# A change to a kernel

A Trainium2 kernel in raw Bass. Each change is traced through the code before it is run; then its result is given, and at the end why.

## The inputs

From the reference program:

~~~python
D_MODEL = 1024
BATCH = 1
SEQ = 512
DEPTH = 2
GRID_W = 64
CTX_LEN = 256
MIX_WIDTH = D_MODEL
NA_HEADS = 6
NA_HEAD_DIM = 64
NA_WIDTH = NA_HEADS * NA_HEAD_DIM
NA_WIN_H = 8
NA_WIN_W = 16
NA_QBLOCK = 16
NA_STRIP = NA_QBLOCK + NA_WIN_W
DIFF_HEADS = 4
DIFF_QK_DIM = 48
DIFF_V_DIM = 2 * DIFF_QK_DIM
DIFF_WIDTH = DIFF_HEADS * DIFF_V_DIM
DIFF_QBLOCK = 128
ROPE_BASE = 10000.0
CONV_WIDTH = MIX_WIDTH - NA_WIDTH - DIFF_WIDTH
CONV_TAPS = 31
COL_SPLITS = (NA_WIDTH, NA_WIDTH, DIFF_WIDTH, DIFF_WIDTH,
              NA_WIDTH, NA_WIDTH, DIFF_WIDTH, DIFF_WIDTH,
              CONV_WIDTH, CONV_WIDTH, CONV_WIDTH)
IN_COLS = 4 * NA_WIDTH + 4 * DIFF_WIDTH + 3 * CONV_WIDTH
EPS = 1e-6
NEG_INF = -1e30
CHUNK = 64
NORM_EPS = 1e-6
FFN_HALF = 0.5
D_FF = 2816
A_HEAD_DIM = 64
A_WIDTH = D_MODEL // 2
A_HEADS = A_WIDTH // A_HEAD_DIM
W_LORA = 64
A_LORA = 64
G_LORA = 128
GN_EPS = 64e-5
A_PROJ = 3 * A_WIDTH + W_LORA + A_LORA + G_LORA
B_WIDTH = D_MODEL // 2
B_BLOCKS = 8
def setup_inputs(seed=0):
    out = dict(first_inputs(seed))
    for name, value in second_inputs(seed + 1).items():
        if name != "x":
            out[name + "_2"] = value
    return out
def setup_inputs(seed=0):
    import zlib
    import numpy as np
    out = dict(_drawn_inputs(seed))
    spreads = {}
    factors = {'na_rpb': 8.0,
     'diff_lq1': 3.847,
     'diff_lk1': 3.18,
     'conv_b': 3.907,
     'conv_ln_b': 6.978,
     'l0_k_k_2': 34.151,
     'l0_k_a_2': 4.872,
     'l0_lnx_b_2': 5.23,
     'l0_gate_a_b_2': 8.0,
     'l0_gate_x_b_2': 8.0,
     'l0_ffn2_post_g_2': 3.397,
     'l1_ffn1_post_g_2': 3.596,
     'l1_ffn2_pre_g_2': 3.256,
     'l1_ffn2_post_g_2': 4.622,
     'l1_mix_post_g_2': 3.031}
    for name, (base, spread) in spreads.items():
        noise = np.random.default_rng([zlib.crc32(name.encode()), seed]).standard_normal(out[name].shape)
        drawn = base * np.exp(spread * noise) if base else spread * noise
        out[name] = __import__('jax').numpy.asarray(drawn.astype(out[name].dtype))
    for name, factor in factors.items():
        out[name] = (out[name] * factor).astype(out[name].dtype)
    return out
~~~

## The kernel

This version passes the check below. Parts that the changes do not touch are left out, as marked.

~~~python
import math
from contextlib import ExitStack
import numpy as np
import concourse.bass as bass
from concourse import mybir
P = 128
D = 1024
DT = D // P
T = 512
TC = 256
TA = T + TC
DEPTH = 2
# ... lines 13 to 16 left out
DF_HEADS, DF_QK = 4, 48
# ... lines 18 to 21 left out
PAD = TAPS // 2
# ... lines 23 to 27 left out
A_W = 512
RW_HEADS = 8
HD = 64
CH = 128
NCH = T // CH
LEVELS = [1, 2, 4, 8, 16, 32, 64]
SB_HEADS = 16
EPS = 1e-6
GN_EPS = 64e-5
# ... lines 37 to 43 left out
def column_table():
# ... lines 45 to 51 left out
        names += [(f + "_pre", 8), (f + "_post", 8)]
    names += [("mu", 14), ("w0", 4), ("a0", 4), ("k_k", 4), ("k_a", 4), ("r_k", 4), ("lnx_g", 4),
              ("lnx_b", 4), ("rconv_w", 16), ("rconv_b", 4), ("ga_b", 4), ("gx_b", 4), ("lam", 4)]
    at, out = 0, {}
    for name, n in names:
        out[name] = (at, n)
        at += n
    return out, at
# ... lines 60 to 66 stand in the diff
def weight_order():
    def groups(l, gs, ctx):
        for g in gs:
            for m in range(4 if g in (2, 6, 7) else 3):
                yield (f"w_in{l}", IN_PIECE[g][m], True)
    for l in range(DEPTH):
        if l == 0:
            for c in range(24):
                yield (f"w_mod{l}", c, False)
        yield from groups(l, NA_GROUPS, l == 0)
        yield from groups(l, LATE_GROUPS, l == 0)
        if l == 0:
            for c in range(24):
                yield ("w_mod1", c, False)
        for c in range(16):
            yield (f"w_out{l}", c, True)
    for name in ("l0_ffn1", "mix0", "l0_ffn2", "l1_ffn1", "mix1", "l1_ffn2"):
        if name == "mix0":
            for c in range(22):
                yield ("l0_w_in", c, True)
            for c in range(8):
                yield ("l0_w_out", c, True)
# ... lines 89 to 105 left out
class Engine:
    def __init__(self, sem):
        self.sem, self.count, self.items, self.reached = sem, 0, [], {}
    def wait(self, after):
        for tok in after:
            if tok is None:
                continue
            sem, value = tok
            if self.reached.get(id(sem), 0) < value:
                self.reached[id(sem)] = value
                self.items.append(lambda e, s=sem, v=value: e.wait_ge(s, v))
    def do(self, fn, after=(), signal=True):
        self.wait(after)
        if signal:
            self.count += 1
            self.items.append(lambda e: fn(e).then_inc(self.sem, 1))
            return (self.sem, self.count)
        self.items.append(fn)
        return None
# ... lines 125 to 127 left out
    def dma(self, out, in_, queue, after=()):
        self.wait(after)
        queue[1] += 16
        s = queue[0]
        self.items.append(lambda e: e.dma_start(out, in_).then_inc(s, 16))
        return (s, queue[1])
# ... lines 134 to 138 left out
        self.buffers, self.n, self.left = buffers, 0, [()] * len(buffers)
    def take(self):
        held = 0
        while self.left[self.n % len(self.buffers)] is None:
            self.n += 1
            held += 1
            assert held < len(self.buffers), "every buffer is held"
        i = self.n % len(self.buffers)
        self.n += 1
        free, self.left[i] = self.left[i], None
        return i, self.buffers[i], list(free)
    def leave(self, i, *tokens):
        self.left[i] = tokens
    def free(self):
        return self.left[self.n % len(self.buffers)] is not None
def build(nc, ins, out_dram, upto=None, probe_dram=None):
# ... lines 155 to 158 left out
    ADD, SUB, MUL, MAX, MIN = ALU.add, ALU.subtract, ALU.mult, ALU.max, ALU.min
    ctx = ExitStack()
    with ctx:
# ... lines 162 to 171 left out
        h_at = nc.sbuf_base
# ... lines 173 to 176 left out
        banks = Ring([pairs[i // 2][:, 512 * (i % 2):512 * (i % 2) + 512] for i in range(8)])
        pe, dve, act, pool, sp = (Engine(sem(n)) for n in ("s_pe", "s_dve", "s_act", "s_pool", "s_sp"))
        raws, splits = Ring(raw_sb), Ring(split_sb)
        raw_q = [[sem(f"s_raw{i}"), 0] for i in range(N_RAW)]
        const_q, par_q, x_q, out_q, gate_q, lora_q, level_q = (
            [sem(n), 0] for n in ("s_const", "s_par", "s_x", "s_out", "s_gate", "s_lora", "s_levels"))
        rpb_q = [[sem(f"s_rpb{i}"), 0] for i in range(2)]
        def C(name, rows=P):
            at, n = CONSTS[name]
            return const[0:rows, at:at + n]
        def col(name, i=0, n=1, rows=P, base=0):
            at = COLUMNS[name][0] + i
            return par[base:base + rows, at:at + n]
        ident, ones, head_ones = C("ident"), C("ones"), C("head_ones")
        class Area:
            made = 0
            def __init__(self, at=None, size=WORK):
                self.at = work_at if at is None else at
                self.end = (h_at + 4 * 2 * DT * TA) if at is not None and at < work_at else work_at + 4 * WORK
            def take(self, *shape, dtype=f32):
                Area.made += 1
                t = nc.alloc_sbuf_tensor_at(f"area{Area.made}", [P, *shape], dtype, offset=self.at)
                self.at += 4 * int(np.prod(shape))
                self.at += -self.at % 32
                assert self.at <= self.end, (self.at - self.end) / 4
                return t[tuple(slice(None) for _ in range(len(shape) + 1))]
# ... lines 203 to 205 left out
        def fence():
            ends = [e.last for e in (pe, dve, act, pool)]
            for e in (dve, act, pool):
                e.wait(ends)
            return ends
# ... lines 211 to 214 left out
        for e in (dve, act, pool, pe):
            e.wait(loaded)
        order = list(weight_order())
        at = {"dma": 0, "split": 0, "use": 0}
# ... lines 219 to 250 left out
        def mm(out, lhsT, rhs, first, last, after=(), signal=None):
            signal = last if signal is None else signal
            return pe.do(lambda e: e.matmul(out, lhsT, rhs, start=first, stop=last, skip_group_check=True),
                         after, signal)
        def mm3(out, w_hi, w_lo, z_hi, z_lo, first, last, after=(), signal=None):
# ... lines 256 to 262 left out
        def tt(e, out, a, b, op, after=()):
            return e.do(lambda g: g.tensor_tensor(out, a, b, op), after)
        def ts(e, out, a, s1, op0, s2=None, op1=None, after=()):
            if op1 is None:
                return e.do(lambda g: g.tensor_scalar(out, a, s1, None, op0), after)
            return e.do(lambda g: g.tensor_scalar(out, a, s1, s2, op0, op1), after)
        def stt(out, a, s, b, op0, op1, after=()):
            return dve.do(lambda g: g.scalar_tensor_tensor(out, a, s, b, op0, op1), after)
        def copy(e, out, a, after=()):
            if e is act:
                return act.do(lambda g: g.activation(out, a, ACT.Copy), after)
            return e.do(lambda g: g.tensor_copy(out, a), after)
        def fn(out, a, f, after=(), scale=1.0, bias=None, accum=None):
            kw = {}
            if bias is not None:
                kw["bias"] = bias
            if accum is not None:
                kw["accum_out"] = accum
            return act.do(lambda g: g.activation(out, a, f, scale=scale, **kw), after)
        def memset(e, out, v, after=()):
            return e.do(lambda g: g.memset(out, v), after)
        def recip(out, a, after=()):
            return dve.do(lambda g: g.reciprocal(out, a), after)
# ... lines 286 to 296 left out
        def mean_square(tiles, n, ring, after, rows=P):
# ... lines 298 to 305 left out
        def rstd_of(out, i, bank, t_mm, n, n_feat, after=(), rows=P, eps=0):
            eps_ap = const[0:rows, CONSTS["eps"][0] + eps:CONSTS["eps"][0] + eps + 1]
            t = fn(out, bank[0:rows, 0:n], ACT.Sqrt, after=[t_mm] + list(after), scale=1.0 / n_feat, bias=eps_ap)
            banks.leave(i, t)
            return recip(out, out, after=[t])
# ... lines 311 to 383 left out
        def split_into(hi, lo, src, after, e_hi=None, e_lo=None):
            t_hi = copy(e_hi or act, hi, src, after=after)
            return [t_hi, tt(e_lo or pool, lo, src, hi.bitcast(f32), SUB, after=[t_hi] + list(after))]
        def project_out(names_of, k_tiles, total, y, sq, after, add=False, last=True):
# ... lines 388 to 425 left out
        def transpose(out, in_, after=(), signal=False):
            k = in_.shape[0]
            return pe.do(lambda e: e.transpose(out, in_, ident[0:k, 0:k]), after, signal)
        def modulation(l, area, filler=None):
# ... lines 430 to 551 left out
        def late_stage(l, total, area, mix, h, h_ready, mod_area):
# ... lines 553 to 627 left out
            def fill(n):
                for _ in range(n):
                    next(taps, None)
# ... lines 631 to 682 left out
            for (c0, c1) in spans(total):
# ... lines 684 to 686 left out
                for m in range(2):
                    tm = mm(bank[:, 0:w], ones, y[:, m, at_:at_ + w], m == 0, m == 1, after=[dve.last] + free)
# ... lines 689 to 695 left out
                for m in range(2):
                    yy = y[:, m, at_:at_ + w]
                    t1 = stt(yy, yy, col(f"ln_g{l}", m), rs[:, 0:w], MUL, MUL, after=[t])
                    t1 = fn(yy, yy, ACT.Silu, after=[t1], bias=col(f"ln_b{l}", m))
                    tt(dve, mix[:, 7 + m, c0:c1], yy, mix[:, 7 + m, c0:c1], MUL, after=[t1])
        def first_layer(l, total, x_toks):
# ... lines 702 to 717 left out
            ends = fence()
            h_area = Area(h_at)
# ... lines 720 to 727 left out
            sq = Ring([area.take(T) for _ in range(2)])
# ... lines 729 to 737 left out
        def ffn(name, f, x_toks):
            ends = fence()
# ... lines 740 to 745 left out
            hi, lo = h
            ends = fence()
# ... lines 748 to 750 left out
            sq = Ring([area.take(T) for _ in range(2)])
            for half in range(2):
                gate = {}
                def consume(m, c0, c1, b, t):
# ... lines 755 to 759 left out
                    r, sg_t, t1 = gate.pop(j)
                    k, a_t, free = act_r.take()
# ... lines 762 to 764 left out
                    t_lo = tt(dve, a_lo[:, j, :], a_t, a_hi[:, j, :].bitcast(f32), SUB, after=[t_hi] + a_free)
# ... lines 766 to 769 left out
                sums = project_out(lambda m: [(name + f"_w_out{half}", 2 * m, FFN_K[0]),
                                              (name + f"_w_out{half}", 2 * m + 1, FFN_K[1])],
                                   [(a_hi[:, k, :], a_lo[:, k, :]) for k in range(n_half)], T, y, sq, [dve.last],
                                   add=(half == 1), last=(half == 1))
            return add_normed(T, lambda j, s: half_g[:, f, j:j + 1], y, sums, Area(mark))
        def even_mixer(x_toks):
            ends = fence()
            h, h_ready = norm(T, lambda j, s: col("l0_mix_pre", j), None, x_toks, ends, Area())
            fence()
            area = Area()
            pa = area.take(14, T + 1)
            mixed = area.take(8, T)
            z = memset(pool, pa[:, :, 0:1], 0.0)
            at_rw = area.at
            tmp = Ring([area.take(T) for _ in range(2)])
            def into_pa(base):
                def go(m, c0, c1, b, t):
                    i = base + m
                    t = copy(act, pa[:, i, 1:T + 1], b, after=[t])
                    r, d, free = tmp.take()
                    t1 = tt(pool, d, pa[:, i, 0:T], pa[:, i, 1:T + 1], SUB, after=[t, z] + free)
                    t2 = stt(pa[:, i, 1:T + 1], d, col("mu", i), pa[:, i, 1:T + 1], MUL, ADD, after=[t1])
                    tmp.leave(r, t2)
                    return t
                return go
            names = [("l0_w_in", c) for c in range(22)]
            project(names[:14], P, h, h_ready, T, into_pa(0))
# ... lines 797 to 806 stand in the diff
            t = fn(c8[:, 0:4], c8[:, 0:4], ACT.Exp, after=[t], scale=-1.0)
            t = fn(c8[:, 0:4], c8[:, 0:4], ACT.Ln, after=[t], bias=ones[:, 0:1])
# ... lines 809 to 921 stand in the diff
            k_area = pa[:, 4:8, 1:T + 1]
# ... lines 923 to 967 stand in the diff
                        b0 = 64 * g
                        t = mm(bank[:, n * P:(n + 1) * P], ar[b0:b0 + 64, 0, n, cs], b_t[b0:b0 + 64, n, cs],
                               True, True, after=free)
                    xs, xts = x_m[:, 4 * g:4 * g + 4, :], xt_m[:, 4 * g:4 * g + 4, :]
# ... lines 972 to 1065 stand in the diff
                banks.leave(i, t)
            ends = fence()
            return out_of_mixer("l0_w_out", mixed, ends, "l0_mix_post", Area(at_rw))
        def out_of_mixer(w_name, z, ends, gain, area):
            h_area = Area(h_at)
            z_hi, z_lo = h_area.take(8, T, dtype=f32r), h_area.take(8, T, dtype=f32r)
            y = h_area.take(DT, T)
            t_in = []
            for k in range(8):
                t_in += split_into(z_hi[:, k, :], z_lo[:, k, :], z[:, k, :], ends, e_lo=dve if k % 2 else pool)
            sq = Ring([area.take(T) for _ in range(2)])
            sums = project_out(lambda m: [(w_name, m, 8)], [(z_hi[:, k, :], z_lo[:, k, :]) for k in range(8)],
                               T, y, sq, t_in)
            return add_normed(T, lambda j, s: col(gain, j), y, sums, area)
        def stick_breaking(x_toks):
            ends = fence()
            h, h_ready = norm(T, lambda j, s: col("l1_mix_pre", j), None, x_toks, ends, Area())
            fence()
            area = Area()
# ... lines 1085 to 1087 left out
            project(names[:16], P, h, h_ready, T, lambda m, c0, c1, b, t:
                    ts(dve, qk[:, m, :], b, HD ** -0.5 if m < 8 else 1.0, MUL, after=[t]))
            project(names[16:], P, h, h_ready, T, to_tokens(v, P, T, vt))
            ready = [act.last, dve.last, pe.last]
            for e in (act, dve, pool):
                e.wait(ready)
# ... lines 1094 to 1101 left out
            def block(tiles, j):
                i, at_ = at_j[j]
# ... lines 1104 to 1108 left out
            def scores(h):
                b0, tile = 64 * (h % 2), h // 2
# ... lines 1111 to 1153 left out
            def values(h):
                i_a, at_t, t_at = heads.pop(h)
                b0 = 64 * (h % 2)
# ... lines 1157 to 1170 left out
            ends = fence()
# ... lines 1172 to 1184 left out
        sp.wait([done])
# ... lines 1186 to 1201 left out
def constants():
    f = np.float32
    out = np.zeros((P, N_CONST), f)
    def put(name, v):
        at, n = CONSTS[name]
        out[:v.shape[0], at:at + n] = v
# ... lines 1208 to 1212 left out
    half = 24
    for b in range(0, 96, half):
# ... lines 1215 to 1217 left out
    put("rot", rot)
    put("half", (np.arange(96) >= DF_QK).astype(f)[:, None])
    put("eps", np.tile(np.array([[EPS, GN_EPS]], f), (P, 1)))
    t = np.arange(T)
    inv = (f(10000.0) ** (-np.arange(0, 24, 2, dtype=f) / f(24))).astype(f)
    cs, sn = np.zeros((96, T), f), np.zeros((96, T), f)
    for q in range(2):
        for part, pos in ((0, t // GRID_W), (1, t % GRID_W)):
            ang = (pos.astype(f)[None, :] * inv[:, None]).astype(f)
            for hh in range(2):
                o = q * 48 + part * 24 + hh * 12
                cs[o:o + 12], sn[o:o + 12] = np.cos(ang), np.sin(ang)
    put("cos", cs)
    put("sin", sn)
    qc = GRID_W - 1 - np.arange(P) % GRID_W
    st = np.clip(qc - WIN_W // 2, 0, GRID_W - WIN_W)
    kc = np.arange(GRID_W)
    ok = (kc[None, :] >= st[:, None]) & (kc[None, :] < st[:, None] + WIN_W)
# ... lines 1236 to 1242 stand in the diff
    return out
def level_mask(n):
    i, j = np.arange(P)[:, None] // n, np.arange(P)[None, :] // n
    m = ((i % 2 == 1) & (j == i - 1)).astype(np.float32)
    return m, m.T
def lay_out(inp):
    f = np.float32
    I = {k: np.asarray(v) for k, v in inp.items()}
# ... lines 1251 to 1254 left out
    def put(name, v, rows=P):
        at, n = COLUMNS[name]
        par[:v.shape[0], at:at + n] = v
    def cols(v):
        return v.reshape(-1, P).T
    for l in range(DEPTH):
        put(f"b_mod{l}", cols(I["b_mod"][l]))
        put(f"g_pre{l}", cols(I["g_pre"][l]))
        put(f"g_post{l}", cols(I["g_post"][l]))
        put(f"subln{l}", I["diff_subln_g"][l][:, None])
        put(f"conv_w{l}", I["conv_w"][l].reshape(TAPS, 2, P).transpose(2, 1, 0).reshape(P, 2 * TAPS))
# ... lines 1266 to 1273 left out
        for g, at in IN_PIECE.items():
# ... lines 1275 to 1296 left out
        for half in range(2):
# ... lines 1298 to 1322 left out
    at = 0
# ... lines 1324 to 1328 left out
def kernel(**inputs):
# ... lines 1330 to 1333 left out
    ins = {n: nc.dram_tensor(f"in_{n}", a.shape, mybir.dt.float32, kind="ExternalInput").ap()
# ... lines 1335 to 1341 left out
~~~

## The check

Each version is built for the chip and then run in the instruction-level simulator with its race detector on. The run must end, and the outputs must be finite and agree with the reference within bounds. A version can fail by a data race, a semaphore race, a deadlock, NaN or inf, wrong values, a read of memory that it has not written, or a refusal by the build. The simulator fills memory that was never written with NaN and refuses most reads of bytes that still belong to an earlier tile.

## Change 1, to the kernel above

~~~diff
--- before.py
+++ after.py
@@ -60,7 +60,7 @@
 COLUMNS, N_COLUMNS = column_table()
 CONSTS, N_CONST = {}, 0
 for _name, _n in (("ident", 128), ("ones", 128), ("head_ones", 128), ("rot", 96), ("half", 1), ("eps", 2),
-                  ("cos", 512), ("sin", 512), ("na_mask", 64), ("upper", 256), ("lower", 128),
+                  ("cos", 512), ("sin", 512), ("na_mask", 64), ("upper", 256), ("pick", 128),
                   ("suffix", 128), ("minus", 128), ("turn", 128)):
     CONSTS[_name] = (N_CONST, _n)
     N_CONST += _n
@@ -797,10 +797,23 @@
             project(names[14:], P, h, h_ready, T,
                     lambda m, c0, c1, b, t: copy(act if m % 2 else dve, mixed[:, m, :], b, after=[t]))
             t_pa = [act.last, dve.last, pool.last]
+            ends = fence()
+            h_area = Area(h_at)
+            ar = h_area.take(2, 4, T)
+            b_t, k_t = h_area.take(4, T), h_area.take(4, T)
+            v_c = h_area.take(A_W)
+            lora = h_area.take(2, T)
+            state, state_mid = h_area.take(4, HD), h_area.take(4, HD)
+            gw = h_area.take(2, 4 * HD)
+            xc, a_t, u_t = (h_area.take(T) for _ in range(3))
+            w2, a2, g2 = lora[0:64, 0, :], lora[64:128, 0, :], lora[:, 1, :]
             area = Area(at_rw)
-            xc, a_t, u_t, tm = area.take(T), area.take(T), area.take(T), area.take(T)
-            gw = area.take(2, 4 * HD)
-            t_gw = sp.dma(gw.rearrange("p a b -> p (a b)"), ins["gate_w"], gate_q, after=t_pa)
+            glo = area.take(T)
+            tot = area.take(4, 3 * NCH)
+            levels = area.take(14, P)
+            tok_l = sp.dma(lora.rearrange("p a b -> p (a b)"), ins["lora"], lora_q, after=ends)
+            t_gw = sp.dma(gw.rearrange("p a b -> p (a b)"), ins["gate_w"], gate_q, after=ends)
+            tok_v = sp.dma(levels.rearrange("p a b -> p (a b)"), ins["levels"], level_q, after=ends)
             lam = col("lam", 0, 4)
             c8 = small[:, C8:C8 + 16]
             t = fn(c8[:, 0:4], lam, ACT.Abs)
@@ -809,113 +822,131 @@
             t1 = ts(dve, c8[:, 4:8], lam, -1.0, MUL, 0.0, MAX)
             t1 = tt(dve, c8[:, 8:12], c8[:, 0:4], c8[:, 4:8], ADD, after=[t, t1])
             t_c8 = ts(dve, c8[:, 12:16], c8[:, 8:12], -8.0, MUL, after=[t1])
+            def rglru(free):
+                tm = pa[:, 13, 1:T + 1]
+                t_end = list(free)
+                for p in range(4):
+                    xb, gb = mixed[:, p, :], mixed[:, 4 + p, :]
+                    t = ts(dve, xc, xb, col("rconv_w", 4 * p + 3), MUL, col("rconv_b", p), ADD, after=t_end)
+                    yield
+                    for k in range(3):
+                        s = 3 - k
+                        t = stt(xc[:, s:T], xb[:, 0:T - s], col("rconv_w", 4 * p + k), xc[:, s:T], MUL, ADD,
+                                after=[t])
+                        yield
+                    outs = []
+                    for g, bias in ((0, "ga_b"), (1, "gx_b")):
+                        i, bank, bfree = banks.take()
+                        for b0 in (0, 64):
+                            tg = mm(bank[b0:b0 + 64, :], gw[b0:b0 + 64, g, p * HD:(p + 1) * HD], xc[b0:b0 + 64],
+                                    True, True, after=[t, t_gw] + bfree)
+                        tg = fn(a_t if g == 0 else u_t, bank[:, :], ACT.Sigmoid, after=[tg] + t_end, bias=col(bias, p))
+                        banks.leave(i, tg)
+                        outs.append(tg)
+                    yield
+                    t1 = ts(dve, a_t, a_t, c8[:, 12 + p:13 + p], MUL, after=outs + [t_c8])
+                    t5 = tt(dve, u_t, u_t, xc, MUL, after=[outs[1]])
+                    t2 = fn(tm, a_t, ACT.Tanh, after=[t1] + t_end, scale=-1.0)
+                    t3 = fn(a_t, a_t, ACT.Exp, after=[t2])
+                    yield
+                    t4 = tt(dve, xb, a_t, a_t, MUL, after=[t3])
+                    yield
+                    t4 = stt(tm, xb, 1.0, tm, ADD, MUL, after=[t4, t2])
+                    t4 = fn(tm, tm, ACT.Sqrt, after=[t4])
+                    yield
+                    t5 = tt(dve, u_t, u_t, tm, MUL, after=[t4, t5])
+                    yield
+                    t5 = dve.do(lambda g_, o=xb, a=a_t, b=u_t: g_.tensor_tensor_scan(o, a, b, 0.0, MUL, ADD),
+                                [t5, t3])
+                    t6 = fn(tm, gb, ACT.Square, after=[t5])
+                    yield
+                    t6 = ts(dve, tm, tm, 0.044715, MUL, 1.0, ADD, after=[t6])
+                    yield
+                    t6 = tt(dve, tm, tm, gb, MUL, after=[t6])
+                    t6 = fn(tm, tm, ACT.Tanh, after=[t6], scale=math.sqrt(2.0 / math.pi))
+                    yield
+                    t6 = stt(tm, tm, 1.0, gb, ADD, MUL, after=[t6])
+                    yield
+                    t6 = stt(gb, tm, 0.5, xb, MUL, MUL, after=[t6])
+                    t_end = [t6]
+                    yield
+            chunk_at = area.at
+            lo, root = area.take(T), area.take(T)
+            wt, at_ = area.take(4, T), area.take(4, T)
+            start = area.take(NCH, CH + 1)
+            decays = [(area.take(NCH, CH + 1), area.take(NCH, CH + 1)) for _ in range(2)]
+            pick = C("pick")
+            t_start = memset(pool, start, 0.0)
+            t_start = memset(pool, start[:, :, 0:1], 1.0, after=[t_start])
+            t_lo = [fn(lo[0:64], pa[0:64, 12, 1:T + 1], ACT.Tanh), copy(act, lo[64:128], pa[64:128, 12, 1:T + 1])]
+            t_glo = fn(glo, pa[:, 13, 1:T + 1], ACT.Sigmoid)
+            t_w, t_a, t_kk, t_sq = [], [], [], []
             for p in range(4):
-                xb = mixed[:, p, :]
-                t = ts(dve, xc, xb, col("rconv_w", 4 * p + 3), MUL, col("rconv_b", p), ADD,
-                       after=t_pa + [act.last, dve.last, pe.last])
-                for k in range(3):
-                    s = 3 - k
-                    t = stt(xc[:, s:T], xb[:, 0:T - s], col("rconv_w", 4 * p + k), xc[:, s:T], MUL, ADD, after=[t])
-                outs = []
-                for g, bias in ((0, "ga_b"), (1, "gx_b")):
-                    i, bank, free = banks.take()
-                    for b0 in (0, 64):
-                        tg = mm(bank[b0:b0 + 64, :], gw[b0:b0 + 64, g, p * HD:(p + 1) * HD], xc[b0:b0 + 64], True, True,
-                                after=[t, t_gw] + free)
-                    dst = a_t if g == 0 else u_t
-                    tg = fn(dst, bank[:, :], ACT.Sigmoid, after=[tg, dve.last], bias=col(bias, p))
-                    banks.leave(i, tg)
-                    outs.append(tg)
-                t1 = ts(dve, a_t, a_t, c8[:, 12 + p:13 + p], MUL, after=outs + [t_c8])
-                t2 = fn(tm, a_t, ACT.Tanh, after=[t1], scale=-1.0)
-                t3 = fn(a_t, a_t, ACT.Exp, after=[t2])
-                t4 = tt(dve, xb, a_t, a_t, MUL, after=[t3])
-                t4 = stt(tm, xb, 1.0, tm, ADD, MUL, after=[t4, t2])
-                t4 = fn(tm, tm, ACT.Sqrt, after=[t4])
-                t5 = tt(dve, u_t, u_t, xc, MUL, after=[outs[1]])
-                t5 = tt(dve, u_t, u_t, tm, MUL, after=[t4, t5])
-                t5 = dve.do(lambda g_, o=xb, a=a_t, b=u_t: g_.tensor_tensor_scan(o, a, b, 0.0, MUL, ADD),
-                            [t5, t3])
-                gb = mixed[:, 4 + p, :]
-                t6 = fn(tm, gb, ACT.Square, after=[t5])
-                t6 = ts(dve, tm, tm, 0.044715, MUL, 1.0, ADD, after=[t6])
-                t6 = tt(dve, tm, tm, gb, MUL, after=[t6])
-                t6 = fn(tm, tm, ACT.Tanh, after=[t6], scale=math.sqrt(2.0 / math.pi))
-                t6 = stt(tm, tm, 1.0, gb, ADD, MUL, after=[t6])
-                t6 = stt(gb, tm, 0.5, xb, MUL, MUL, after=[t6])
-            ends = fence()
-            h_area = Area(h_at)
-            ar = h_area.take(2, 4, T)
-            b_t, k_t = h_area.take(4, T), h_area.take(4, T)
-            v_all = h_area.take(NCH, A_W)
-            lora = h_area.take(2, T)
-            tok_l = sp.dma(lora.rearrange("p a b -> p (a b)"), ins["lora"], lora_q, after=ends)
-            w2, a2, g2 = lora[0:64, 0, :], lora[64:128, 0, :], lora[:, 1, :]
-            def v_tok(c, h):
-                return v_all[:, c, h * HD:(h + 1) * HD]
-            area = Area(at_rw)
-            glo = area.take(T)
-            tot = area.take(4, 2 * NCH)
-            levels = area.take(14, P)
-            tok_v = sp.dma(levels.rearrange("p a b -> p (a b)"), ins["levels"], level_q, after=ends)
-            chunk_at = area.at
-            lo = area.take(T)
-            sc = [area.take(T) for _ in range(4)]
-            pb = area.take(NCH, CH + 1)
-            ones_row = area.take(CH)
-            t = fn(lo[0:64], pa[0:64, 12, 1:T + 1], ACT.Tanh)
-            t = copy(act, lo[64:128], pa[64:128, 12, 1:T + 1])
-            t = fn(glo, pa[:, 13, 1:T + 1], ACT.Sigmoid)
-            t_one = memset(pool, ones_row, 1.0)
-            t_pb = memset(pool, pb[:, :, 0:1], 1.0)
-            ready = [t, t_one, t_pb]
+                i, bank, free = banks.take()
+                t = mm(bank[:, :], w2[:, p * P:(p + 1) * P], lo[0:64], True, True, after=free + [tok_l] + t_lo)
+                t_w.append(fn(wt[:, p, :], bank[:, :], ACT.Sigmoid, after=[t], bias=col("w0", p)))
+                banks.leave(i, t_w[p])
+                i, bank, free = banks.take()
+                t = mm(bank[:, :], a2[:, p * P:(p + 1) * P], lo[64:128], True, True, after=free)
+                t_a.append(fn(at_[:, p, :], bank[:, :], ACT.Sigmoid, after=[t], bias=col("a0", p)))
+                banks.leave(i, t_a[p])
+                t_kk.append(ts(dve, b_t[:, p, :], pa[:, 4 + p, 1:T + 1], col("k_k", p), MUL))
+                t_sq.append(fn(k_t[:, p, :], b_t[:, p, :], ACT.Square, after=[t_kk[p]]))
+            def per_head(src, after):
+                i, bank, free = banks.take()
+                for p in range(4):
+                    t = mm(bank[32 * p:32 * p + 32, :], head_ones[:, 48:80], src(p), True, True,
+                           after=free + [after[p]], signal=True)
+                return i, bank, t
+            def to_heads(v, p, after):
+                i, bank, free = banks.take()
+                return i, bank, mm(bank[:, :], pick[32 * p:32 * p + 32, :], v[32 * p:32 * p + 32], True, True,
+                                   after=free + after)
+            i, bank, t = per_head(lambda p: k_t[:, p, :], t_sq)
+            t = fn(root, bank[:, :], ACT.Sqrt, after=[t])
+            banks.leave(i, t)
+            t = ts(dve, root, root, 1e-12, MAX, after=[t])
+            t = recip(root, root, after=[t])
+            for p in range(4):
+                i, bank, t2 = to_heads(root, p, [t])
+                t_kk[p] = tt(dve, b_t[:, p, :], b_t[:, p, :], bank[:, :], MUL, after=[t2])
+                banks.leave(i, t_kk[p])
             def by_chunk(v):
                 return v.rearrange("p (c n) -> p c n", c=NCH)
-            t_first = None
+            def each_token(v):
+                return v.rearrange("p (c n) -> p c n", n=1).broadcast_to((P, NCH, CH + 1))
+            d_free = [[], []]
             for p in range(4):
                 r, k, v = (pa[:, 4 * q + p, 1:T + 1] for q in range(3))
-                wt, at_, kk, km = sc
-                i, bank, free = banks.take()
-                tm_ = mm(bank[:, :], w2[:, p * P:(p + 1) * P], lo[0:64], True, True, after=free + [tok_l] + ready)
-                t1 = fn(wt, bank[:, :], ACT.Sigmoid, after=[tm_, dve.last, pool.last], bias=col("w0", p))
-                banks.leave(i, t1)
-                i, bank, free = banks.take()
-                tm_ = mm(bank[:, :], a2[:, p * P:(p + 1) * P], lo[64:128], True, True, after=free)
-                t2 = fn(at_, bank[:, :], ACT.Sigmoid, after=[tm_], bias=col("a0", p))
-                banks.leave(i, t2)
-                t1 = fn(wt, wt, ACT.Exp, after=[t1], scale=-math.exp(-0.5))
-                t3 = ts(dve, kk, k, col("k_k", p), MUL, after=[t1, pe.last])
-                t4 = fn(km, kk, ACT.Square, after=[t3])
-                i, bank, free = banks.take()
-                t4 = mm(bank[:, :], head_ones, km, True, True, after=free + [t4])
-                t4 = fn(km, bank[:, :], ACT.Sqrt, after=[t4])
-                banks.leave(i, t4)
-                t4 = ts(dve, km, km, 1e-12, MAX, after=[t4])
-                t4 = recip(km, km, after=[t4])
-                t4 = tt(dve, kk, kk, km, MUL, after=[t4])
-                for c in range(NCH):
-                    t5 = dve.do(lambda g, c=c: g.tensor_tensor_scan(pb[:, c, 1:CH + 1], wt[:, c * CH:(c + 1) * CH],
-                                                                    ones_row, 1.0, MUL, MUL),
-                                [t1, t_one, t_pb] + ([t_first] if t_first else []))
-                t5 = copy(dve, tot[:, p, 0:NCH], pb[:, :, CH // 2], after=[t5])
-                t5 = recip(tot[:, p, NCH:2 * NCH], tot[:, p, 0:NCH], after=[t5])
-                for c in range(NCH):
-                    t6 = ts(dve, pb[:, c, :], pb[:, c, :], tot[:, p, NCH + c:NCH + c + 1], MUL, after=[t5])
-                t7 = copy(dve, tot[:, p, NCH:2 * NCH], pb[:, :, CH], after=[t6])
-                t8 = stt(by_chunk(ar[:, 0, p, :]), by_chunk(kk), -1.0, pb[:, :, 0:CH], MUL, MUL, after=[t4, t7])
-                t9 = tt(dve, by_chunk(ar[:, 1, p, :]), by_chunk(r), pb[:, :, 1:CH + 1], MUL, after=[t7])
-                t10 = recip(pb[:, :, 1:CH + 1], pb[:, :, 1:CH + 1], after=[t9, t8])
-                t11 = tt(dve, kk, kk, at_, MUL, after=[t8, t2])
-                t12 = tt(dve, by_chunk(b_t[:, p, :]), by_chunk(kk), pb[:, :, 1:CH + 1], MUL, after=[t10, t11])
-                t13 = ts(dve, at_, at_, -1.0, ADD, col("k_a", p), MUL, after=[t11])
-                t13 = stt(k, at_, 1.0, k, ADD, MUL, after=[t13, t3])
-                t14 = tt(dve, by_chunk(k_t[:, p, :]), by_chunk(k), pb[:, :, 1:CH + 1], MUL, after=[t10, t13])
-                t_first = memset(dve, pb[:, :, 0:1], 1.0, after=[t14])
+                dec, inv = decays[p % 2]
+                kk, a_p = b_t[:, p, :], at_[:, p, :]
+                td = []
+                for d, sign in ((dec, -1.0), (inv, 1.0)):
+                    t_zero = memset(pool, d[:, :, 0:1], 0.0, after=d_free[p % 2])
+                    t = fn(d[:, :, 1:CH + 1], by_chunk(wt[:, p, :]), ACT.Exp,
+                           after=[t_w[p]] + d_free[p % 2], scale=sign * math.exp(-0.5))
+                    td.append(dve.do(lambda g, d=d: g.tensor_tensor_scan(
+                        d.rearrange("p c n -> p (c n)"), d.rearrange("p c n -> p (c n)"),
+                        start.rearrange("p c n -> p (c n)"), 0.0, MUL, ADD), [t, t_start, t_zero]))
+                mid, end, inv_mid = (tot[:, p, n * NCH:(n + 1) * NCH] for n in range(3))
+                t1 = copy(dve, mid, dec[:, :, CH // 2], after=td)
+                t2 = copy(dve, inv_mid, inv[:, :, CH // 2], after=td)
+                t3 = tt(dve, dec, dec, each_token(inv_mid), MUL, after=[t1, t2])
+                t4 = tt(dve, inv, inv, each_token(mid), MUL, after=[t1, t2])
+                t5 = copy(dve, end, dec[:, :, CH], after=[t3])
+                t9 = tt(pool, by_chunk(ar[:, 1, p, :]), by_chunk(r), dec[:, :, 1:CH + 1], MUL, after=[t3])
+                t8 = stt(by_chunk(ar[:, 0, p, :]), by_chunk(kk), -1.0, dec[:, :, 0:CH], MUL, MUL, after=[t_kk[p], t3])
+                t11 = tt(pool, kk, kk, a_p, MUL, after=[t8, t_a[p]])
+                t12 = tt(pool, by_chunk(kk), by_chunk(kk), inv[:, :, 1:CH + 1], MUL, after=[t4, t11])
+                t13 = ts(dve, a_p, a_p, -1.0, ADD, col("k_a", p), MUL, after=[t11])
+                t13 = stt(k, a_p, 1.0, k, ADD, MUL, after=[t13])
+                t14 = tt(dve, by_chunk(k_t[:, p, :]), by_chunk(k), inv[:, :, 1:CH + 1], MUL, after=[t4, t13])
                 t15 = stt(r, r, col("r_k", p), k, MUL, MUL, after=[t13, t9])
                 i, bank, free = banks.take()
                 t15 = mm(bank[:, :], head_ones, r, True, True, after=free + [t15])
                 t15 = tt(dve, r, bank[:, :], v, MUL, after=[t15])
                 banks.leave(i, t15)
+                d_free[p % 2] = [t5, t9, t12, t14, t8]
             ends = fence()
             area = Area(chunk_at)
             x_m, xt_m, m_ab_t, m_ak_t, m_rb_t, m_rk_t, t1_m = (area.take(8, P) for _ in range(7))
@@ -923,45 +954,57 @@
             b_tok, k_tok = k_area[:, 0, :], k_area[:, 1, :]
             sa, rhs = k_area[:, 2, :], k_area[:, 3, :]
             m_off = Ring([area.take(4, P) for _ in range(2)])
-            state, state_mid = h_area.take(4, HD), h_area.take(4, HD)
             upper = C("upper").rearrange("p (a b) -> p a b", a=2)
-            lower = C("lower")
             for e in (dve, pool):
                 e.wait([tok_v])
             lv = lambda n, tr: levels[:, 2 * n + tr, :]
             t_s = memset(dve, state, 0.0)
+            beside = rglru(ends)
+            def fill(n=1):
+                for _ in range(n):
+                    next(beside, None)
+            def v_tok(h):
+                return v_c[:, h * HD:(h + 1) * HD]
             def slot_of(h):
                 return 4 * (h % 2) + h // 2
             def rep(m, n):
                 return m.rearrange("p (a b) -> p a b", a=1).broadcast_to((P, n, P))
+            def halves(v, n, odd):
+                return v.rearrange("p g (a t n) -> p g a t n", t=2, n=n)[:, :, :, odd, :]
+            def packed(bank, n):
+                return bank[:, 0:256].rearrange("p (g a n) -> p g a n", g=4, n=n)
             for c in range(NCH):
                 cs = slice(c * CH, (c + 1) * CH)
-                gate_c = [act.last, dve.last, pool.last, pe.last]
                 for e in (act, dve, pool):
-                    e.wait(gate_c)
-                for src, dst in ((lambda p: pa[:, 8 + p, 1 + c * CH:1 + (c + 1) * CH], None),
+                    e.wait([pe.last])
+                for src, dst in ((lambda p: pa[:, 8 + p, 1 + c * CH:1 + (c + 1) * CH], v_c),
                                  (lambda p: b_t[:, p, cs], b_tok), (lambda p: k_t[:, p, cs], k_tok)):
                     i, bank, free = banks.take()
                     for p in range(4):
                         t = transpose(bank[:, p * P:(p + 1) * P], src(p), after=free + ends, signal=(p == 3))
-                    t2 = copy(act, v_all[:, c, :] if dst is None else dst, bank[:, :], after=[t])
+                    t2 = copy(act, dst, bank[:, :], after=[t])
                     banks.leave(i, t2)
+                t_tok = t2
+                t_m = {}
+                def masked(left, m1, m2, half):
+                    for odd in range(2):
+                        i, bank, free = banks.take()
+                        b0 = 64 * odd
+                        for n in range(2):
+                            pair = 2 * half + n
+                            t = mm(bank[:, n * 256:(n + 1) * 256].rearrange("p (a b) -> p a b", a=2),
+                                   left[b0:b0 + 64, pair, cs], ar[b0:b0 + 64, :, pair, cs], True, True,
+                                   after=free + ends)
+                        v4 = bank[:, :].rearrange("p (n a b) -> p n a b", n=2, a=2)
+                        at4 = 4 * odd + 2 * half
+                        for a_, m in ((0, m1), (1, m2)):
+                            t2 = tt(dve, m[:, at4:at4 + 2, :], v4[:, :, a_, :], rep(upper[:, a_, :], 2), MUL,
+                                    after=[t])
+                        banks.leave(i, t2)
+                        t_m[odd] = t2
                 for half in range(2):
-                    for left, m1, m2 in ((b_t, m_ab_t, m_rb_t), (k_t, m_ak_t, m_rk_t)):
-                        for odd in range(2):
-                            i, bank, free = banks.take()
-                            b0 = 64 * odd
-                            for n in range(2):
-                                pair = 2 * half + n
-                                t = mm(bank[:, n * 256:(n + 1) * 256].rearrange("p (a b) -> p a b", a=2),
-                                       left[b0:b0 + 64, pair, cs], ar[b0:b0 + 64, :, pair, cs], True, True,
-                                       after=free + ends)
-                            v4 = bank[:, :].rearrange("p (n a b) -> p n a b", n=2, a=2)
-                            at4 = 4 * odd + 2 * half
-                            for a_, m in ((0, m1), (1, m2)):
-                                t2 = tt(dve, m[:, at4:at4 + 2, :], v4[:, :, a_, :], rep(upper[:, a_, :], 2), MUL,
-                                        after=[t])
-                            banks.leave(i, t2)
+                    masked(b_t, m_ab_t, m_rb_t, half)
+                t_xs = [None, None]
                 for g in range(2):
                     i, bank, free = banks.take()
                     for n in range(4):
@@ -972,94 +1015,109 @@
                     t = tt(dve, xs, bank[:, :].rearrange("p (n b) -> p n b", n=4), rep(lv(0, 0), 4), MUL, after=[t])
                     banks.leave(i, t)
                     t = tt(dve, xs, xs, rep(ident, 4), ADD, after=[t])
-                    t = tt(dve, xts, m_ab_t[:, 4 * g:4 * g + 4, :], rep(lv(0, 1), 4), MUL, after=[dve.last])
-                    t_x = tt(dve, xts, xts, rep(ident, 4), ADD, after=[t])
-                t_xs = [t_x, t_x]
+                    t = tt(dve, xts, m_ab_t[:, 4 * g:4 * g + 4, :], rep(lv(0, 1), 4), MUL, after=[t_m[g]])
+                    t_xs[g] = tt(dve, xts, xts, rep(ident, 4), ADD, after=[t])
+                for half in range(2):
+                    masked(k_t, m_ak_t, m_rk_t, half)
                 for n_l in range(1, 7):
+                    size = 2 ** n_l
+                    t_c = [None, None]
                     for g in range(2):
                         gs4 = slice(4 * g, 4 * g + 4)
                         r_, off, ofree = m_off.take()
-                        t_off = tt(pool, off, m_ab_t[:, gs4, :], rep(lv(n_l, 1), 4), MUL, after=[t_x] + ofree)
+                        t_off = tt(pool, off, m_ab_t[:, gs4, :], rep(lv(n_l, 1), 4), MUL, after=[t_m[g]] + ofree)
                         i, bank, free = banks.take()
                         for n in range(4):
                             t = mm(bank[:, n * P:(n + 1) * P], off[:, n, :], x_m[:, 4 * g + n, :], True, True,
                                    after=free + [t_off, t_xs[g]])
                         m_off.leave(r_, pe.last)
-                        tc1 = copy(act, t1_m[:, gs4, :], bank[:, :].rearrange("p (n b) -> p n b", n=4),
-                                   after=[t])
-                        banks.leave(i, tc1)
-                        outs = []
-                        i2, bank2, free2 = banks.take()
-                        for n in range(4):
-                            t = mm(bank2[:, n * P:(n + 1) * P], t1_m[:, 4 * g + n, :], xt_m[:, 4 * g + n, :], True, True,
-                                   after=free2 + [tc1])
+                        t_c[g] = copy(act, t1_m[:, gs4, :], bank[:, :].rearrange("p (n b) -> p n b", n=4), after=[t])
+                        banks.leave(i, t_c[g])
+                    for g in range(2):
+                        gs4 = slice(4 * g, 4 * g + 4)
+                        one = lambda n: slice(4 * g + n, 4 * g + n + 1)
                         if n_l < 6:
                             i3, bank3, free3 = banks.take()
                             for n in range(4):
-                                t3_ = mm(bank3[:, n * P:(n + 1) * P], xt_m[:, 4 * g + n, :], t1_m[:, 4 * g + n, :],
-                                         True, True, after=free3)
-                            t4_ = tt(dve, x_m[:, gs4, :], x_m[:, gs4, :],
-                                     bank3[:, :].rearrange("p (n b) -> p n b", n=4), ADD, after=[t3_, dve.last])
-                            banks.leave(i3, t4_)
-                        t_xs[g] = tt(dve, xt_m[:, gs4, :], xt_m[:, gs4, :],
-                                     bank2[:, :].rearrange("p (n b) -> p n b", n=4), ADD, after=[pe.last])
+                                t3 = mm(packed(bank3, size)[:, n], xt_m[:, 4 * g + n, :],
+                                        halves(t1_m[:, one(n), :], size, 0)[:, 0], True, True, after=free3 + [t_c[g]])
+                            xe = halves(x_m[:, gs4, :], size, 0)
+                            t3 = tt(dve, xe, xe, packed(bank3, size), ADD, after=[t3, t_xs[g]])
+                            banks.leave(i3, t3)
+                        i2, bank2, free2 = banks.take()
+                        for n in range(4):
+                            t = mm(packed(bank2, size)[:, n], t1_m[:, 4 * g + n, :],
+                                   halves(xt_m[:, one(n), :], size, 1)[:, 0], True, True, after=free2 + [t_c[g]])
+                        xo = halves(xt_m[:, gs4, :], size, 1)
+                        t_xs[g] = tt(dve, xo, xo, packed(bank2, size), ADD, after=[t, t_xs[g]])
                         banks.leave(i2, t_xs[g])
+                        fill()
                 for p in range(4):
                     t_sm = ts(dve, state_mid[:, p, :], state[:, p, :], tot[:, p, c:c + 1], MUL, after=[t_s])
+                t_r = []
                 for odd in range(2):
                     i, bank, free = banks.take()
                     b0 = 64 * odd
                     for n in range(4):
                         o = bank[:, n * HD:(n + 1) * HD]
                         mm(o, ar[b0:b0 + 64, 0, n, cs], state_mid[b0:b0 + 64, n, :], True, False,
-                           after=free + [t_sm, act.last])
-                        t = mm(o, m_ak_t[:, 4 * odd + n, :], v_tok(c, 2 * n + odd), False, True)
+                           after=free + [t_sm, t_tok, t_m[1]])
+                        t = mm(o, m_ak_t[:, 4 * odd + n, :], v_tok(2 * n + odd), False, True)
                     t = copy(act, rhs[:, 256 * odd:256 * odd + 256], bank[:, 0:256], after=[t])
+                    t_r.append(t)
                     banks.leave(i, t)
+                fill()
                 i, bank, free = banks.take()
                 for h in range(8):
                     t2 = mm(bank[:, h * HD:(h + 1) * HD], xt_m[:, h, :], rhs[:, h * HD:(h + 1) * HD], True, True,
-                            after=free + [t] + t_xs)
+                            after=free + t_r + t_xs)
                 t_sa = copy(act, sa, bank[:, :], after=[t2])
                 banks.leave(i, t_sa)
-                i, bank, free = banks.take()
-                for h in range(8):
-                    b0 = 64 * (h % 2)
-                    o = bank[b0:b0 + 64, (h // 2) * P:(h // 2 + 1) * P]
-                    mm(o, state_mid[b0:b0 + 64, h // 2, :], ar[b0:b0 + 64, 1, h // 2, cs], True, False,
-                       after=free + [t_sa])
-                    m_h = slot_of(h)
-                    mm(o, sa[:, m_h * HD:(m_h + 1) * HD], m_rb_t[:, m_h, :], False, False)
-                    t_y = mm(o, v_tok(c, h), m_rk_t[:, m_h, :], False, True)
                 i2, bank2, free2 = banks.take()
                 for h in range(8):
                     b0 = 64 * (h % 2)
                     o = bank2[b0:b0 + 64, (h // 2) * HD:(h // 2 + 1) * HD]
                     m_h = slot_of(h)
-                    mm(o, b_tok[:, h * HD:(h + 1) * HD], sa[:, m_h * HD:(m_h + 1) * HD], True, False, after=free2)
-                    t_n = mm(o, k_tok[:, h * HD:(h + 1) * HD], v_tok(c, h), False, True)
+                    mm(o, k_tok[:, h * HD:(h + 1) * HD], v_tok(h), True, False, after=free2)
+                    t_n = mm(o, b_tok[:, h * HD:(h + 1) * HD], sa[:, m_h * HD:(m_h + 1) * HD], False, True, after=[t_sa])
                 t_s = tt(dve, state, state_mid, bank2[:, 0:256].rearrange("p (a b) -> p a b", a=4), ADD, after=[t_n])
                 banks.leave(i2, t_s)
                 for p in range(4):
                     t_s2 = ts(dve, state[:, p, :], state[:, p, :], tot[:, p, NCH + c:NCH + c + 1], MUL, after=[t_s])
                 t_s = t_s2
-                y_c, sq_c = x_m[:, 0:4, :], x_m[:, 4:8, :]
-                t = copy(act, y_c, bank[:, :].rearrange("p (a b) -> p a b", a=4), after=[t_y, dve.last])
+                i, bank, free = banks.take()
+                for h in range(8):
+                    b0 = 64 * (h % 2)
+                    o = bank[b0:b0 + 64, (h // 2) * P:(h // 2 + 1) * P]
+                    mm(o, state_mid[b0:b0 + 64, h // 2, :], ar[b0:b0 + 64, 1, h // 2, cs], True, False, after=free)
+                    m_h = slot_of(h)
+                    mm(o, sa[:, m_h * HD:(m_h + 1) * HD], m_rb_t[:, m_h, :], False, False)
+                    t_y = mm(o, v_tok(h), m_rk_t[:, m_h, :], False, True)
+                t = copy(act, pa[:, 8:12, 1 + c * CH:1 + (c + 1) * CH], bank[:, :].rearrange("p (a b) -> p a b", a=4),
+                         after=[t_y])
                 banks.leave(i, t)
+            fill(100)
+            y_at = lambda p: pa[:, 8 + p, 1:T + 1]
+            ends = fence()
+            sq = [x_m[:, 0:4, :], x_m[:, 4:8, :], xt_m[:, 0:4, :], xt_m[:, 4:8, :]]
+            sq = [v.rearrange("p a b -> p (a b)") for v in sq]
+            root = t1_m[:, 0:4, :].rearrange("p a b -> p (a b)")
+            t_sq = []
+            for p in range(4):
                 i, bank, free = banks.take()
-                flat = lambda v: v.rearrange("p a b -> p (a b)")
-                t = mm(bank[:, :], head_ones, flat(y_c), True, True, after=free + [t])
-                t = stt(flat(y_c), bank[:, :], -1.0 / HD, flat(y_c), MUL, ADD, after=[t])
+                t = mm(bank[:, :], head_ones, y_at(p), True, True, after=free + ends)
+                t = stt(y_at(p), bank[:, :], -1.0 / HD, y_at(p), MUL, ADD, after=[t])
                 banks.leave(i, t)
-                t2 = fn(flat(sq_c), flat(y_c), ACT.Square, after=[t])
-                i, bank, free = banks.take()
-                t2 = mm(bank[:, :], head_ones, flat(sq_c), True, True, after=free + [t2])
-                t2 = rstd_of(flat(sq_c), i, bank, t2, 512, HD, eps=1)
-                tt(dve, mixed[:, 0:4, cs], y_c, sq_c, MUL, after=[t2])
+                t_sq.append(fn(sq[p], y_at(p), ACT.Square, after=[t]))
+            i, bank, t = per_head(lambda p: sq[p], t_sq)
+            t_rs = rstd_of(root, i, bank, t, T, HD, eps=1)
             for p in range(4):
                 m = mixed[:, p, :]
-                t = ts(dve, m, m, col("lnx_g", p), MUL, col("lnx_b", p), ADD, after=[dve.last])
-                t = tt(dve, m, m, pa[:, p, 1:T + 1], ADD, after=[t])
+                i, bank, t = to_heads(root, p, [t_rs])
+                t = tt(dve, m, bank[:, :], y_at(p), MUL, after=[t])
+                banks.leave(i, t)
+                t = ts(dve, m, m, col("lnx_g", p), MUL, col("lnx_b", p), ADD, after=[t])
+                t = tt(pool, m, m, pa[:, p, 1:T + 1], ADD, after=[t])
                 i, bank, free = banks.take()
                 t2 = mm(bank[:, :], g2[:, p * P:(p + 1) * P], glo, True, True, after=free)
                 t = tt(dve, m, bank[:, :], m, MUL, after=[t, t2])
@@ -1236,7 +1294,7 @@
     put("na_mask", np.where(ok, f(0), f(NEG)).astype(f))
     i, j = np.arange(P)[:, None], np.arange(P)[None, :]
     put("upper", np.concatenate([(i < j), (i <= j)], 1).astype(f))
-    put("lower", (j < i).astype(f))
+    put("pick", (i % 32 == 16 * (j // HD)).astype(f))
     put("suffix", -(i >= j).astype(f))
     put("turn", np.kron(np.eye(2), np.eye(GRID_W)[::-1]).astype(f))
     put("minus", -np.ones((P, P), f))
~~~

### Trace

1. The hunks in order.
   - CONSTS: `lower` (128 columns) becomes `pick` (128 columns), so offsets are unchanged.
   - After projection: a fence, then `h_area` holds ar, b_t, k_t, v_c, lora, state, state_mid, gw, xc, a_t, u_t. `area` holds glo, tot (now 3*NCH), levels. Three DMAs go on lora_q, gate_q, level_q.
   - RG-LRU becomes generator `rglru`, with scratch tm = `pa[:, 13, 1:T+1]`.
   - Decay preparation: scans over NCH*(CH+1), two `decays` pairs, `per_head`/`to_heads` through 32-row PSUM slices, some pool ops.
   - Chunk loop: waits shrink to `pe.last`, half-width level products, y goes to `pa[:, 8:12]`, `fill()` interleaves the generator.
   - Tail: group norm once over T. `constants()` fills `pick`.

2. Space. `h_area` spans 4*2*8*768 = 49152 bytes. Takes in floats: 4096 + 4096 + 512 + 1024 + 512 + 512 + 1536 = 12288, or 49152 bytes, with zero slack. Would alignment push it over? Each take is a multiple of 32 bytes, and `out_of_mixer` fills the same area with 4096*3 = 12288 floats under the same assert, so the base is aligned. In `area`, the preparation after chunk_at is 1024 + 4096 + 516 + 2064 floats plus padding, about 7720, below the chunk phase's unchanged 8192. Growth is 64 bytes from `tot`. WORK is left out, and that growth is small.

3. Overlay on h and tmp. PE read h and the `tmp` ring used at_rw. `ends = fence()` precedes the new takes. ACT, DVE and Pool wait on all four ends, and all three DMAs carry `after=ends`. Each DMA has its own semaphore. The readers are PE with `tok_l` and `t_gw`, and DVE and Pool with `e.wait([tok_v])`. Closed.

4. Is `per_head` right? `head_ones[:, 48:80]` has 16 columns on each side of 64. If `head_ones` is the 64-block pattern its use implies (its fill is left out), rows 32p..32p+15 hold head 2p and the next 16 head 2p+1. `pick` is one where i%32 = 16*(j//64): row 0 feeds columns 0..63, row 16 feeds 64..127. That matches. Output starts are 0, 32, 64, 96, and `to_heads` contracts 32 rows at the same starts. The Trainium skill's TensorE page gives exactly 0/32/64/96 as legal tile positions. Each `start` covers its own quadrant, so the four slices of one bank do not clear each other, and all 128 rows are written before Sqrt reads them. In `to_heads` each row tile writes its own taken bank.

5. Decay scan. `start` is 1 at column 0 of each chunk and 0 elsewhere; `d` column 0 is 0. At column 0: 0*state + 1 = 1. At column j: a running product. Could 0*state be NaN? The inverse product is at most exp(0.6065*128), about 5e33, which is finite; the forward one is about 2e-34, still normal. `dec` times `inv_mid` equals the old division by the midpoint. `mid` stays raw in tot[0:4], `end` is taken after t3 in tot[4:8], as the chunk loop expects.

6. Ordering in preparation. For p=0, Pool clears column 0, ACT writes columns 1..128, and the scan waits `[t, t_start, t_zero]`. At p=2 the first pair is reused: `d_free` lists t5, t9, t12, t14, t8, which covers the last DVE and Pool readers of both tiles. t11 overwrites kk after t8; t13 changes a_p after t11; t15 overwrites r after t9. k_t held squares read by PE, and t14 follows t_kk, which came through PE's results. Pool's back-to-back t11 and t12 use the same partitions and carry a wait. No Pool operand is in PSUM.

7. Chunk entry: is `pe.last` enough without the other engines' ends?
   - ACT rewrites v_c, b_tok, k_tok, t1_m, rhs, sa. All their readers are PE.
   - DVE rewrites m_ab_t, which Pool read in chunk c-1 for `off`. Each such Pool op is waited by a PE matmul (`t_off`), and `pe.last` follows it.
   - x_m, xt_m, state_mid have PE readers, and DVE readers in order behind tokens.
   - The last PE instruction of a chunk is t_y, which signals because `last` is True.
   The Trainium skill's TensorE page says matmuls complete in program order, so the count covers earlier matmuls.

8. `t_m`. Odd 0 fills slots 0-3, odd 1 slots 4-7, so `t_m[g]` matches group g. The token from half 1 covers half 0, since VectorE is strict FIFO. After `masked(k_t, ...)` it names later tokens still. The rhs matmul waits `t_m[1]`, the last DVE mask, covering m_ak_t, and m_rb_t and m_rk_t for the later y.

9. Half-width products. At n_l=1, size 2: a=32, 64 columns per head, 256 per bank. T1 = Off*X has nonzero columns only in even blocks, so X*T1 changes only even columns of x_m, and its transpose only odd columns of xt_m. At n_l=3 size is 8, a=8. At n_l=6 size is 64, a=1, columns 64..127 of xt_m, and x_m is no longer needed. Operands have three free dimensions at most, and the skill's three 3-D patterns for tensor_tensor allow that.
   Hazards: the x_m update waits bank3's matmul, which is behind the `off` matmul reading x_m. The xt_m update waits bank2's, behind bank3's read. At the next level t1_m is overwritten after a PE matmul later than both readers.

10. Generator. `rglru(ends)` takes the post-preparation fence, so pa[13] is free of glo's read. Per p it yields 14 times, 56 in all; the loop fills 13 per chunk, 52, and `fill(100)` finishes. Does a yield hold a bank? The yield comes after both gates' `leave`, so none is held, and every `fill()` in the loop also sits after its banks are left. For p=1, xc waits t6 of p=0, which descends from the gate matmuls' readers; tm and a_t are written with `t_end`. It touches mixed, and the chunk loop no longer writes mixed.

11. State and y. k_tok*v starts and sa's product accumulates next into the same columns; later starts in the bank touch only finished groups. y for chunk c lands in pa[8:12], chunk c. Its v was transposed by PE earlier, and DVE's read of v was fenced. Chunk c+1 reads other columns.

12. Tail. A fence follows `fill(100)`. Views of x_m, xt_m, t1_m serve as scratch. The first matmul waits `ends`, so PE also has glo ordered. The mean is removed, root = 1/sqrt(sum/64 + eps), and m is overwritten only after RG-LRU has finished with mixed[0:4]. The gated product waits Pool's addition and PE's. The final fence covers Pool.

13. Could emission order deadlock? Every wait names a token already emitted, including through the generator, so there is no cycle. A left-out use of `C("lower")` cannot be excluded.

14. Forecast: no fault followed to a failure. The riskiest access is DVE rewriting m_ab_t in a new chunk after Pool's reads; it is closed by `e.wait([pe.last])` together with `after=free + [t_off, t_xs[g]]`. Residual doubt lies in the exact h_area fit and the 96-partition matmul operands. A pass is expected.

Verdict before the run: it passes the check (chance of passing: 85 in 100).

### Result

The version passed the check.

## Why change 1 passed

A near version produced NaN or inf:

~~~text
NonfiniteError: area142_190 has 21 nonfinite elements, 0.031795058139534885%
~~~

From that version to this one:

~~~diff
--- before.py
+++ after.py
@@ -879,5 +879,4 @@
             t_start = memset(pool, start, 0.0)
             t_start = memset(pool, start[:, :, 0:1], 1.0, after=[t_start])
-            t_zero = [memset(pool, d[:, :, 0:1], 0.0) for two in decays for d in two]
             t_lo = [fn(lo[0:64], pa[0:64, 12, 1:T + 1], ACT.Tanh), copy(act, lo[64:128], pa[64:128, 12, 1:T + 1])]
             t_glo = fn(glo, pa[:, 13, 1:T + 1], ACT.Sigmoid)
@@ -924,9 +923,10 @@
                 td = []
                 for d, sign in ((dec, -1.0), (inv, 1.0)):
+                    t_zero = memset(pool, d[:, :, 0:1], 0.0, after=d_free[p % 2])
                     t = fn(d[:, :, 1:CH + 1], by_chunk(wt[:, p, :]), ACT.Exp,
-                           after=[t_w[p]] + t_zero + d_free[p % 2], scale=sign * math.exp(-0.5))
+                           after=[t_w[p]] + d_free[p % 2], scale=sign * math.exp(-0.5))
                     td.append(dve.do(lambda g, d=d: g.tensor_tensor_scan(
                         d.rearrange("p c n -> p (c n)"), d.rearrange("p c n -> p (c n)"),
-                        start.rearrange("p c n -> p (c n)"), 0.0, MUL, ADD), [t, t_start]))
+                        start.rearrange("p c n -> p (c n)"), 0.0, MUL, ADD), [t, t_start, t_zero]))
                 mid, end, inv_mid = (tot[:, p, n * NCH:(n + 1) * NCH] for n in range(3))
                 t1 = copy(dve, mid, dec[:, :, CH // 2], after=td)
~~~

The riskiest place is column 0 of the `decays` tiles. The scan restarts each chunk only if that column is 0: `start` adds 1 there, and the product carried from the previous chunk is multiplied by the column. The scan works in place, so it leaves 1 there; `t3` and `t4` then scale it, leaving `inv_mid` in `dec` and `mid` in `inv`. `decays[p % 2]` returns the pair of p=0 again at p=2, and the pair of p=1 again at p=3.

The line `t_zero = memset(pool, d[:, :, 0:1], 0.0, after=d_free[p % 2])` clears the column in every trip, after the previous readers, and the scan waits on `t_zero`.

The near version cleared once, before the loop. At p=2 the first chunk is safe, since the scan starts from 0.0. At later boundaries the old product enters, multiplied by a nonzero leftover. In `inv`, whose factors after column 0 are all at least 1, growth then carries through several chunks and can pass the fp32 range; one chunk is bounded near 5e33.

The message fits: 21 elements at 0.031795% means 66048 in the tile, which is 128 × 516, or 128 × NCH × (CH + 1). The tile it names, `area142`, is likely an `inv` one. The rule comes from the code's own scan.

On a chip. No chip run of this version is shown, and a pass in the simulator leaves that open.

The trace in hindsight. The forecast was right. Steps 5 and 6 decided it, but only in part: step 5 stated "`d` column 0 is 0" and step 6 followed the clear at p=0 and the order of reuse at p=2. Neither noted that the in-place scan and the scaling leave a nonzero value, so that the clear must be repeated. Step 14 named another access as riskiest. The recounts hold: 12288 floats in `h_area`, 14 yields per p, 56 against 52 fills. The pass settles the doubts about the exact `h_area` fit, the operands at partition 96 in the simulator, and a left-out use of `C("lower")` on the built path. Step 4 rested on the left-out fill of `head_ones`, as it said.

To carry over. When a segmented scan runs in place on reused buffers, check that the zeros marking each segment's start are written again on every reuse, after the old readers and before the scan.
